# A change to a kernel

A Trainium2 kernel in Tile. Each change is traced through the code before it is run; then its result is given, and at the end why.

## The inputs

From the reference program:

~~~python
D_MODEL = 1024
BATCH = 1
SEQ = 512
DEPTH = 1
MIX_WIDTH = D_MODEL
RET_HEADS = 4
RET_DK = MIX_WIDTH // (2 * RET_HEADS)
RET_DV = MIX_WIDTH // (2 * RET_HEADS)
RET_WIDTH = RET_HEADS * RET_DV
RET_CHUNK = 128
DIFF_HEADS = 4
DIFF_DQK = MIX_WIDTH // (4 * DIFF_HEADS)
DIFF_DV = 2 * DIFF_DQK
DIFF_WIDTH = DIFF_HEADS * DIFF_DV
Q_BLOCK = 128
IN_SPLITS = [RET_HEADS * RET_DK, RET_HEADS * RET_DK, RET_WIDTH, RET_WIDTH,
             DIFF_HEADS * 2 * DIFF_DQK, DIFF_HEADS * 2 * DIFF_DQK, DIFF_WIDTH]
IN_COLS = sum(IN_SPLITS)
IN_OFFSETS = [int(o) for o in np.cumsum(IN_SPLITS)[:-1]]
PEER_HEADS = 8
PEER_TOPK = 16
N_KEYS = 128
N_EXPERTS = N_KEYS * N_KEYS
PEER_DQ = 256
PEER_TOKEN_BLOCK = 128
RMS_EPS = 1e-6
NEG_INF = -1e30
CHUNK = 64
EPS = 1e-6
N_HEADS_A = 8
N_KV_A = 2
HEAD_DIM = 64
ROT_DIM = HEAD_DIM // 4
ROPE_THETA = 500000.0
N_IDX_HEADS = 8
IDX_DIM = 32
IDX_ROT_DIM = IDX_DIM // 4
TOPK_MAX = 256
WIDTH_A = N_HEADS_A * HEAD_DIM
N_POOL_GROUPS = 4
def setup_inputs(seed=0):
    out = dict(first_inputs(seed))
    for name, value in second_inputs(seed + 1).items():
        if name != "x":
            out[name + "_2"] = value
    return out
def setup_inputs(seed=0):
    import zlib
    import numpy as np
    out = dict(_drawn_inputs(seed))
    spreads = {}
    factors = {'diff_lambda': 6.481,
     'diff_subln_g': 3.642,
     'norm_ffn_g': 3.312,
     'norm_g_2': 5.734,
     'merge_bias_2': 8.0,
     'q_norm_g_2': 8.0,
     'k_norm_g_2': 8.0}
    for name, (base, spread) in spreads.items():
        noise = np.random.default_rng([zlib.crc32(name.encode()), seed]).standard_normal(out[name].shape)
        drawn = base * np.exp(spread * noise) if base else spread * noise
        out[name] = __import__('jax').numpy.asarray(drawn.astype(out[name].dtype))
    for name, factor in factors.items():
        out[name] = (out[name] * factor).astype(out[name].dtype)
    return out
~~~

## The kernel

This version passes the check below. Parts that the changes do not touch are left out, as marked.

~~~python
from contextlib import ExitStack
import numpy as np
import concourse.bass as bass
import concourse.tile as tile
from concourse import mybir
F32 = mybir.dt.float32
F32R = mybir.dt.float32r
BF16 = mybir.dt.bfloat16
F16 = mybir.dt.float16
I32 = mybir.dt.int32
U32 = mybir.dt.uint32
AF = mybir.ActivationFunctionType
OP = mybir.AluOpType
AX = mybir.AxisListType
P = 128
D = 1024
T = 512
NT = T // P
# ... lines 19 to 23 left out
def shape_constants():
    r = np.arange(P, dtype=np.float64)
    d = np.arange(T, dtype=np.float64)
    parts = {"ident": np.eye(P)}
    ret = np.zeros((P, 4, NT, P))
    for h in range(4):
        lg = np.log1p(-np.exp2(-5.0 - h))
        for m in range(NT):
            rel = (NT - 1 - m) * P + r[None, :] - r[:, None]
            ret[:, h, m] = np.where(rel >= 0, np.exp(lg * np.maximum(rel, 0)), 0.0)
    parts["ret"] = ret.reshape(P, -1)
    dist = r[:, None] - (d[None, :] - (T - P))
    parts["ali"] = np.where(dist >= 0, -dist, NEG)
    parts["row"] = np.tile(np.arange(float(P)), (P, 1))
    half = r // 64
    parts["blk"] = np.where(half[None, :] <= half[:, None], 0.0, NEG)
    parts["iota"] = np.tile(np.arange(16.0), (P, 1))
    fa = np.float32(500000.0) ** (-np.arange(8, dtype=np.float32) / np.float32(8))
    fi = np.float32(500000.0) ** (-np.arange(4, dtype=np.float32) / np.float32(4))
    parts["freq"] = np.tile(np.concatenate([fa, fi]).astype(np.float32), (P, 1))
    cnt = np.stack([1.0 / np.minimum(np.arange(16) + 1, w) for w in (2, 4, 8, 16)])
    parts["icnt"] = np.tile(cnt.reshape(1, -1), (P, 1))
    at, out = {}, []
    n = 0
    for k, v in parts.items():
        v = np.asarray(v, np.float32)
        at[k] = (n, v.shape[1])
        n += v.shape[1]
        out.append(v)
    return np.ascontiguousarray(np.concatenate(out, axis=1)), at
def bcast_rows(ap, n):
    return bass.AP(tensor=ap.tensor, offset=ap.offset, ap=[[0, P], [1, n]])
class Net:
    def __init__(self, tc, ctx, a, const_at, dbg=None):
        self.tc, self.nc, self.ctx, self.a = tc, tc.nc, ctx, a
        self.dbg = dbg or {}
        self.const_at = const_at
        nc = self.nc
        pool = lambda name, bufs=1, **k: ctx.enter_context(tc.tile_pool(name=name, bufs=bufs, **k))
        self.keep = pool("keep")
        self.wk = pool("wk", 2)
# ... lines 65 to 78 stand in the diff
        self.nc.sync.dma_start(t, self.a["consts"][:, o:o + n])
        return t
    def row(self, pool, ap, n, name, **k):
        t = pool.tile([P, n], F32, name=name, **k)
        self.nc.sync.dma_start(t, bcast_rows(ap, n))
        return t
    def show(self, name, ap, idx=None):
        if name in self.dbg:
            o = self.a["dbg_" + name]
            self.nc.sync.dma_start(o if idx is None else o[idx], ap)
    def acc(self):
        return self.ps.tile([P, 512], F32, name="acc", bufs=4)
    def sc(self):
        return self.ps.tile([P, 512], F32, name="sc", bufs=2)
    def sa(self, i):
        return self.acc() if i % 2 else self.sc()
    def tr(self):
        return self.ps.tile([P, 4, P], F32, name="tr", bufs=2)
    def split(self, hi, lo, src, eng=None):
        self.nc.scalar.activation(hi, src, AF.Copy)
        (eng or self.nc.vector).tensor_tensor(lo, src, hi.bitcast(F32), OP.subtract)
    def rstd(self, ss, n, width):
        nc = self.nc
        ms = self.wk.tile([P, 16], F32, name="ms", bufs=3)
        nc.vector.tensor_scalar(ms[:, :n], ss, 1.0 / width, EPS, op0=OP.mult, op1=OP.add)
        r = self.wk.tile([P, 16], F32, name="rstd", bufs=3)
        nc.gpsimd.tensor_tensor(r[:, :n], ms[:, :n], self.half[:, :n], OP.pow)
        return r
    def norm(self, out, x, g, scratch=None):
        nc = self.nc
        ss = self.wk.tile([P, 1], F32, name="ss", bufs=3)
        nc.scalar.activation(out if scratch is None else scratch, x, AF.Square, accum_out=ss)
        r = self.rstd(ss, 1, D)
        nc.vector.scalar_tensor_tensor(out, x, r[:, :1], g, op0=OP.mult, op1=OP.mult)
    def tsplit(self, hl, src, k0, i):
        nc = self.nc
        for j in range(0, src.shape[1] // P, 4):
            p = self.tr()
            for c in range(4):
                nc.tensor.transpose(p[:, c, :], src[:, (j + c) * P:(j + c + 1) * P], self.ident)
            at = (slice(None), slice(k0 + j, k0 + j + 4), slice(i * P, (i + 1) * P))
            self.split(hl[0][at], hl[1][at], p)
    def pair(self, n):
        hi = self.tp.tile([P, 8, n * P], F32R, name="Thi", padded_shape=[P, 8, self.tpn * P])
        lo = self.tp.tile([P, 8, n * P], F32R, name="Tlo", padded_shape=[P, 8, self.tpn * P])
        return hi, lo
    def weights(self, w, c0, n, nk):
        nc = self.nc
        for kk in range(0, nk, 2):
            raw, hi, lo = self.blocks()
            v = lambda b: b[:, :2 * n].rearrange("p (a n) -> p a n", a=2)
            raw, hi, lo = v(raw), v(hi), v(lo)
            nc.sync.dma_start(raw, w[kk * P:(kk + 2) * P, c0:c0 + n].rearrange("(a p) n -> p a n", p=P))
            self.turn += 1
            self.split(hi, lo, raw, nc.gpsimd if self.turn % self.lo_of[1] < self.lo_of[0] else None)
# ... lines 134 to 136 left out
    def blocks(self):
        raw = self.ws.tile([P, D], F32, name="raw", bufs=self.nraw)
        hi = self.ws.tile([P, D], F32R, name="whi", bufs=3)
        lo = self.ws.tile([P, D], F32R, name="wlo", bufs=3)
        return raw, hi, lo
    def proj(self, hl, w, c0, n, nk, ntile, evac, k0=0):
        hi, lo = hl
        ps = [self.acc() for _ in range(ntile)]
        mm = self.nc.tensor.matmul
        for k, wh, wl in self.weights(w, c0, n, nk):
            for i in range(ntile):
                s = slice(i * P, (i + 1) * P)
                mm(ps[i][:, :n], hi[:, k0 + k, s], wh, start=k == 0, stop=False)
                mm(ps[i][:, :n], hi[:, k0 + k, s], wl, start=False, stop=False)
                mm(ps[i][:, :n], lo[:, k0 + k, s], wh, start=False, stop=k == nk - 1)
        for i in range(ntile):
            evac(i, ps[i][:, :n])
    def projT(self, hl, w, c0, ntile, dst, scales, pool):
# ... lines 155 to 157 left out
        mm = nc.tensor.matmul
        if ntile == 1:
            def evac(i, p):
                t = pool.tile([P, 512], F32, name="pjt")
                nc.scalar.activation(t, p, AF.Copy)
# ... lines 163 to 165 left out
                if len(set(scales)) == 1:
                    nc.scalar.activation(dst, q, AF.Copy, scale=scales[0])
                else:
                    for c in range(4):
                        nc.scalar.activation(dst[:, c, :], q[:, c, :], AF.Copy, scale=scales[c])
            self.proj(hl, w, c0, 512, 8, 1, evac)
            return
        ps = [self.acc() for _ in range(4)]
        for k, wh, wl in self.weights(w, c0, 512, 8):
            for c in range(4):
                s = slice(c * P, (c + 1) * P)
                mm(ps[c][:, :ncol], wh[:, s], hi[:, k, :], start=k == 0, stop=False)
                mm(ps[c][:, :ncol], wh[:, s], lo[:, k, :], start=False, stop=False)
                mm(ps[c][:, :ncol], wl[:, s], hi[:, k, :], start=False, stop=k == 7)
        for c in range(4):
            nc.scalar.activation(dst[:, c, :], ps[c][:, :ncol], AF.Copy, scale=scales[c])
    def mixer_setup(self, pool):
        nc, a = self.nc, self.a
        self.rmask = self.const(pool, "ret")
        self.abias = self.const(pool, "ali")
        self.rkT = pool.tile([P, 4, T], F32, name="rkT")
        self.dkT = pool.tile([P, 4, T], F32, name="dkT")
        self.rv = pool.tile([P, NT, 512], F32, name="rv")
        self.dv = pool.tile([P, NT, 512], F32, name="dv")
        gs = self.row(pool, a["diff_subln_g"], P, "g_sub")
        nc.vector.tensor_scalar(gs, gs, 1.0 - LI, None, op0=OP.mult)
        self.gs = gs
        lam = pool.tile([P, 4], F32, name="lam")
        with self.tc.tile_pool(name="lp", bufs=1) as lpp:
            lp = self.row(lpp, a["diff_lambda"], 256, "lp")
            scr = lpp.tile([P, 64], F32, name="scr")
            for i in range(2):
                nc.vector.scalar_tensor_tensor(scr, lp[:, 128 * i:128 * i + 64], 1.0,
                                               lp[:, 128 * i + 64:128 * i + 128], op0=OP.mult, op1=OP.mult,
                                               accum_out=lam[:, 2 + i:3 + i])
        nc.scalar.activation(lam[:, 2:4], lam[:, 2:4], AF.Exp)
        nc.vector.memset(lam[:, 0:1], 1.0)
        nc.vector.tensor_tensor(lam[:, 1:2], lam[:, 3:4], lam[:, 2:3], OP.subtract)
        nc.vector.tensor_scalar(lam[:, 1:2], lam[:, 1:2], -LI, None, op0=OP.add)
        self.lam = lam
    def mixer(self, ts):
        nc, tc = self.nc, self.tc
        w = self.a["w_in"][0]
        n = len(ts)
        t0 = ts[0]
        cols = slice(t0 * P, (t0 + n) * P)
# ... lines 212 to 218 stand in the diff
                self.tsplit(hl, h, 0, i)
            qT = mq.tile([P, 4, n * P], F32, name="rqT")
            sg = mq.tile([P, n, 512], F32, name="sg")
            dqT = mq.tile([P, 4, n * P], F32, name="dqT")
            def put(dst, i0=0, f=AF.Copy):
                return lambda i, p: nc.scalar.activation(dst[:, i0 + i, :], p, f)
            self.projT(hl, w, 0, n, qT, [1.0] * 4, mw)
            self.projT(hl, w, 512, n, self.rkT[:, :, cols], [P ** -0.5] * 4, mw)
            self.proj(hl, w, 1024, 512, 8, n, put(self.rv, t0))
            self.proj(hl, w, 1536, 512, 8, n, put(sg, 0, AF.Silu))
            self.projT(hl, w, 2048, n, dqT, [64 ** -0.5 / s for s in slopes], mw)
            self.projT(hl, w, 2560, n, self.dkT[:, :, cols], [1.0] * 4, mw)
            self.proj(hl, w, 3072, 512, 8, n, put(self.dv, t0))
            hl = self.pair(n)
            for i, t in enumerate(ts):
                mix = mw.tile([P, D], F32, name="mix", bufs=1)
                qs = slice(i * P, (i + 1) * P)
                w_ = (t + 1) * P
                o = self.acc()
                for h in range(4):
                    s = self.sa(h)
# ... lines 240 to 248 left out
                o = self.acc()
                for h in range(4):
                    pe = []
                    sm = mw.tile([P, 2], F32, name="sm", bufs=3)
                    for p in range(2):
                        s = self.sa(p)
                        r = slice(64 * p, 64 * p + 64)
                        nc.tensor.matmul(s[:, :w_], dqT[r, h, qs], self.dkT[r, h, :w_], start=True, stop=True)
                        pe.append(self.expo(mw, s[:, :w_], self.abias[:, T - w_:T], w_, sm[:, p:p + 1], f"p{p}", slopes[h], 2 - p))
# ... lines 258 to 260 left out
                    nc.vector.scalar_tensor_tensor(pe[0], pe[1], sm[:, 1:2], pe[0], op0=OP.mult, op1=OP.add)
# ... lines 262 to 266 left out
                self.show("mix", mix, slice(t * P, (t + 1) * P))
                self.tsplit(hl, mix, 0, i)
            for c in (0, 512):
                def add(i, p):
                    x = self.xs[ts[i]][:, c:c + 512]
                    nc.vector.tensor_tensor(x, p, x, OP.add)
                self.proj(hl, self.a["w_out"][0], c, 512, 8, n, add)
            for t in ts:
                self.show("x1", self.xs[t], slice(t * P, (t + 1) * P))
    def expo(self, pool, s, bias, n, sm, name, scale=1.0, bufs=2):
# ... lines 277 to 279 left out
        nc.vector.tensor_tensor_reduce(e, s, bias, -scale, -GONE, OP.add, OP.min, accum_out=mx)
        nc.scalar.activation(e, e, AF.Exp, bias=mx, scale=-1.0, accum_out=sm)
        return e
    def transposed(self, pool, src, n):
        nc = self.nc
        p = self.tr()
        for j in range(n):
            nc.tensor.transpose(p[:, j, :], src[:, j * P:(j + 1) * P], self.ident)
        t = pool.tile([P, n, P], F32, name="aT", padded_shape=[P, 4, P])
        nc.scalar.activation(t, p[:, :n, :], AF.Copy)
        return t
    def headnorm(self, o, scale, dst):
        nc = self.nc
        ss = self.wk.tile([P, 4], F32, name="hss", bufs=3)
        for h in range(4):
            s = slice(h * P, (h + 1) * P)
            nc.scalar.activation(dst[:, s], o[:, s], AF.Square, accum_out=ss[:, h:h + 1])
        r = self.rstd(ss, 4, P)
        for h in range(4):
            s = slice(h * P, (h + 1) * P)
            nc.vector.scalar_tensor_tensor(dst[:, s], o[:, s], r[:, h:h + 1], scale(h), op0=OP.mult, op1=OP.mult)
    def top16(self, pool, v, ix, src, n):
        nc = self.nc
        w = pool.tile([P, n], F32, name=f"top{n}")
        nc.vector.max(v[:, 0:8], src)
        nc.vector.max_index(ix[:, 0:8], v[:, 0:8], src)
        nc.vector.match_replace(w, v[:, 0:8], src, GONE)
        nc.vector.max(v[:, 8:16], w)
        nc.vector.max_index(ix[:, 8:16], v[:, 8:16], w)
    def select_setup(self, pool):
        nc = self.nc
        iota = self.const(pool, "iota")
        self.iota = pool.tile([P, 16], BF16, name="iotab")
        nc.vector.tensor_copy(self.iota, iota)
        self.skT = pool.tile([P, 16, P], F32, name="skT")
        with self.tc.tile_pool(name="skp", bufs=2) as skp:
            for j in range(0, 16, 4):
                sk = skp.tile([P, 4, P], F32, name="sk")
                nc.sync.dma_start(sk, self.a["peer_subkeys"][0, j // 2:j // 2 + 2].rearrange("h p k d -> k (h p) d"))
                p = self.tr()
                for i in range(4):
                    nc.tensor.transpose(p[:, i, :], sk[:, i, :], self.ident)
                nc.scalar.activation(self.skT[:, j:j + 4, :], p, AF.Copy)
    def scores(self, ts, sp, sw):
# ... lines 324 to 340 stand in the diff
            self.projT(hl, a["peer_wq"][0], b * 512, n, qT, [1.0] * 4, sw)
            for i, t in enumerate(ts):
                p = self.sc()
                for j in range(4):
                    nc.tensor.matmul(p[:, j * P:(j + 1) * P], qT[:, j, i * P:(i + 1) * P],
                                     self.skT[:, 4 * b + j, :], start=True, stop=True)
                nc.scalar.activation(self.s[t][:, 4 * b:4 * b + 4, :].rearrange("p a b -> p (a b)"), p, AF.Copy)
        return hl
    def select(self, t, sw, idx):
        nc = self.nc
        full = [P, 8, 16, 16]
        flat = lambda x: x.rearrange("p a b -> p (a b)")
        v = sw.tile([P, 8, 2, 16], F32, name="v")
        ix = sw.tile([P, 8, 2, 16], U32, name="ix")
        for h in range(8):
            for q in range(2):
                self.top16(sw, v[:, h, q, :], ix[:, h, q, :], self.s[t][:, 2 * h + q, :], P)
        cand = sw.tile([P, 8, 136], F32, name="cand", bufs=1)
        nc.vector.tensor_tensor(cand[:, :, 0:128].rearrange("p h (a b) -> p h a b", b=16),
                                v[:, :, 0, 0:8, None].to_broadcast([P, 8, 8, 16]),
                                v[:, :, 1, None, :].to_broadcast([P, 8, 8, 16]), OP.add)
        nc.vector.tensor_tensor(cand[:, :, 128:136], v[:, :, 0, 8:16],
                                v[:, :, 1, 0:1].to_broadcast([P, 8, 8]), OP.add)
        cv = sw.tile([P, 8, 16], F32, name="cv")
        ci = sw.tile([P, 8, 16], U32, name="ci")
        for h in range(8):
            self.top16(sw, cv[:, h, :], ci[:, h, :], cand[:, h], 136)
        ixb = sw.tile([P, 8, 2, 16], BF16, name="ixb", bufs=1)
        nc.vector.tensor_copy(ixb, ix)
        cu = sw.tile([P, 3, 8, 16], U32, name="cu", bufs=1)
# ... lines 371 to 373 left out
        cf = sw.tile([P, 3, 8, 16], F32, name="cf", bufs=1)
        nc.vector.tensor_copy(cf, cu)
        ab = sw.tile([P, 2, 8, 16], BF16, name="ab", bufs=1)
        d = sw.tile([P, 8, 16], F32, name="d", bufs=1)
        nc.vector.scalar_tensor_tensor(flat(d), flat(cf[:, 2]), -120.0, flat(cf[:, 0]), op0=OP.add, op1=OP.subtract)
        nc.vector.scalar_tensor_tensor(flat(d), flat(cf[:, 2]), 127.5, flat(d), op0=OP.is_gt, op1=OP.mult)
        nc.vector.tensor_tensor(ab[:, 0], cf[:, 0], d, OP.add)
        nc.vector.scalar_tensor_tensor(flat(ab[:, 1]), flat(cf[:, 2]), 127.5, flat(cf[:, 1]), op0=OP.is_lt, op1=OP.mult)
        fnd = sw.tile([P, 3, 8, 16], F32, name="fnd", bufs=1)
        for q in range(2):
            oh = sw.tile([P, 8, 16, 16], BF16, name="oh", bufs=1)
            nc.vector.tensor_tensor(oh, ab[:, q, :, :, None].to_broadcast(full),
                                    self.iota[:, None, None, :].to_broadcast(full), OP.is_equal)
            nc.vector.tensor_tensor(oh, oh, ixb[:, :, q, None, :].to_broadcast(full), OP.mult)
            nc.vector.tensor_reduce(fnd[:, q], oh, AX.X, OP.add)
        gw = self.ga.tile([P, 8, 16], F32, name=f"gw{t}", bufs=1) if t in GATHER else fnd[:, 2]
        sm = sw.tile([P, 8], F32, name="gsm")
        f3 = [P, 8, 16]
        nc.vector.tensor_tensor(gw, cv, cv[:, :, 0:1].to_broadcast(f3), OP.subtract)
        nc.scalar.activation(gw, gw, AF.Exp)
        nc.vector.tensor_reduce(sm, gw, AX.X, OP.add)
        nc.vector.reciprocal(sm, sm)
        nc.vector.tensor_tensor(gw, gw, sm[:, :, None].to_broadcast(f3), OP.mult)
        self.show("gw", flat(gw), slice(t * P, (t + 1) * P))
        if t in GATHER:
            ei = self.ga.tile([P, P], I32, name=f"ei{t}", bufs=1)
            nc.vector.scalar_tensor_tensor(ei, flat(fnd[:, 0]), 128.0, flat(fnd[:, 1]), op0=OP.mult, op1=OP.add)
            self.ei[t], self.gw[t] = ei, flat(gw)
        else:
            p = self.tr()
            for j in range(3):
                nc.tensor.transpose(p[:, j, :], flat(fnd[:, j]), self.ident)
            o = DENSE.index(t) * P
# ... lines 407 to 511 stand in the diff
        nc.sync.dma_start(pi, a["positions_2"][0].rearrange("(n p) -> p n", p=P))
        freq = self.const(pool, "freq")
        pf = pool.tile([P, NT], F32, name="pf")
        nc.vector.tensor_copy(pf, pi)
        full = [P, NT, 12]
        ang = pool.tile(full, F32, name="ang")
        nc.vector.tensor_tensor(ang, pf[:, :, None].to_broadcast(full), freq[:, None, :].to_broadcast(full), OP.mult)
        k = pool.tile(full, F32, name="kk")
        magic = 1.5 * 2.0 ** 23
        nc.vector.tensor_scalar(k, ang, 1.0 / TWO_PI, magic, op0=OP.mult, op1=OP.add)
        nc.vector.tensor_scalar(k, k, -magic, None, op0=OP.add)
        c1 = 6.28125
        c2 = round((TWO_PI - c1) * 2 ** 19) / 2 ** 19
        c3 = TWO_PI - c1 - c2
        for c in (c1, c2, c3):
            nc.vector.scalar_tensor_tensor(ang, k, -c, ang, op0=OP.mult, op1=OP.add)
        lim = 3.1415925
        sin = pool.tile(full, F32, name="sin")
        cos = pool.tile(full, F32, name="cos")
        nc.vector.tensor_scalar(sin, ang, lim, -lim, op0=OP.min, op1=OP.max)
        nc.vector.tensor_scalar(cos, ang, float(np.pi / 2), None, op0=OP.add)
        nc.vector.tensor_scalar(k, cos, float(np.pi), -TWO_PI, op0=OP.is_gt, op1=OP.mult)
        nc.vector.tensor_tensor(cos, cos, k, OP.add)
# ... lines 535 to 538 left out
    def rope(self, pool, x, n, half, cos, sin):
# ... lines 540 to 549 left out
        nc.vector.tensor_tensor(t2, w[:, 2], w[:, 3], OP.add)
    def second_setup(self, pool):
        nc, a = self.nc, self.a
        self.cos, self.sin = self.rope_tables(pool)
        self.psc = self.row(pool, a["pool_scale_2"], 512, "psc")
        gqk = pool.tile([P, 2, 64], F32, name="gqk")
        nc.sync.dma_start(gqk[:, 0], bcast_rows(a["q_norm_g_2"], 64))
        nc.sync.dma_start(gqk[:, 1], bcast_rows(a["k_norm_g_2"], 64))
        nc.vector.tensor_scalar(gqk[:, 0], gqk[:, 0], 64 ** -0.5, None, op0=OP.mult)
        self.gqk = gqk
        self.blk = self.const(pool, "blk")
        self.icnt = self.const(pool, "icnt")
        self.pw = pool.tile([P, 4, P], F32, name="pw")
        nc.sync.dma_start(self.pw, a["pool_w_2"][0].rearrange("g c d -> c g d"))
        self.kT = pool.tile([P, T], F32, name="kT2")
        self.kiT = pool.tile([P, T], F32, name="kiT")
        self.vn = pool.tile([P, NT, P], F32, name="vn")
        self.tail = pool.tile([P, 4, 16], F32, name="tail")
        nc.gpsimd.memset(self.tail, 0.0)
    def second(self, ts, bp, bw):
        nc, a = self.nc, self.a
        w = a["w_in_2"][0]
        n = len(ts)
# ... lines 573 to 584 stand in the diff
            self.tsplit(hl, h, 0, i)
        wide = 16 + ncol
        qk = bp.tile([P, n, 640], F32, name="qk", padded_shape=[P, 2, 640])
        qi = bp.tile([P, n, 296], F32, name="qi", padded_shape=[P, 2, 296])
        za = bp.tile([P, n, 512], F32, name="za", padded_shape=[P, 2, 512])
        zb = bp.tile([P, n, 512], F32, name="zb", padded_shape=[P, 2, 512])
        uT = bp.tile([P, 4, wide], F32, name="uT", padded_shape=[P, 4, 16 + 2 * P])
        G = bp.tile([P, n, 2 * D], F32, name="G", padded_shape=[P, 2, 2 * D])
        def put_q(i, p):
            nc.scalar.activation(qk[:, i, 0:512], p, AF.Copy)
        def put_kv(i, p):
            nc.scalar.activation(qk[:, i, 512:640], p[:, 0:128], AF.Copy)
            nc.vector.tensor_copy(self.vn[:, ts[i], :], p[:, 128:256])
            nc.vector.tensor_copy(qi[:, i, 0:20], p[:, 256:276])
        def put_qi(i, p):
            nc.scalar.activation(qi[:, i, 20:296], p, AF.Copy)
        self.proj(hl, w, 0, 512, 8, n, put_q)
        self.proj(hl, w, 512, 276, 8, n, put_kv)
        self.proj(hl, w, 788, 276, 8, n, put_qi)
        qT = bp.tile([P, 4, ncol], F32, name="qT2", padded_shape=[P, 4, 2 * P])
        qiT = bp.tile([P, 2, ncol], F32, name="qiT", padded_shape=[P, 2, 2 * P])
        for i, t in enumerate(ts):
# ... lines 607 to 610 left out
            nc.vector.tensor_reduce(ss, sq, AX.X, OP.add)
# ... lines 612 to 626 left out
            nc.scalar.activation(qT[:, :, i * P:(i + 1) * P], p, AF.Copy)
# ... lines 628 to 632 left out
            nc.scalar.activation(self.kT[:, t * P:(t + 1) * P], p[:, 0, :], AF.Copy)
            nc.scalar.activation(qiT[:, :, i * P:(i + 1) * P], p[:, 1:3, :], AF.Copy)
            nc.scalar.activation(self.kiT[:, t * P:(t + 1) * P], p[:, 3, :], AF.Copy)
# ... lines 636 to 645 left out
        for b in range(4):
            mb = self.row(bw, a["merge_bias_2"][0, b // 2, (b % 2) * 512:], 512, "mb")
            def put_g(i, p):
                d = G[:, i, b * 512:(b + 1) * 512]
                nc.vector.tensor_tensor(d, p, mb, OP.add)
                nc.scalar.activation(d, d, AF.Sigmoid)
            self.proj(hl, w, 2600 + b * 512, 512, 8, n, put_g)
        hl = self.pair(n)
        for i, t in enumerate(ts):
            av = self.attend(t, i, qT, qiT, qi[:, i, 288:296], za[:, i, :], bw)
            self.show("a2", av, slice(t * P, (t + 1) * P))
            self.tsplit(hl, av, 0, i)
        pl = self.pooled(uT, t0, ncol, bw)
        for i, t in enumerate(ts):
            p = self.sc()
# ... lines 661 to 664 left out
            self.show("b2", bv, slice(t * P, (t + 1) * P))
            self.tsplit(hl, bv, 4, i)
        for c in (0, 512):
            def put_a(i, p):
                d = G[:, i, c:c + 512]
                nc.vector.tensor_tensor(d, p, d, OP.mult)
            def put_b(i, p):
                d, o = G[:, i, D + c:D + c + 512], G[:, i, c:c + 512]
                nc.vector.tensor_tensor(d, p, d, OP.mult)
                nc.vector.tensor_tensor(o, o, d, OP.add)
            self.proj(hl, a["w_branch_a_2"][0], c, 512, 4, n, put_a)
            self.proj(hl, a["w_branch_b_2"][0], c, 512, 4, n, put_b, k0=4)
        hl = self.pair(n)
        for i in range(n):
            self.tsplit(hl, G[:, i, 0:D], 0, i)
        for c in (0, 512):
            def put_o(i, p):
                o = bw.tile([P, 512], F32, name="o")
                nc.vector.tensor_tensor(o, p, self.xs[ts[i]][:, c:c + 512], OP.add)
                nc.sync.dma_start(a["out"][0, ts[i] * P:(ts[i] + 1) * P, c:c + 512], o)
            self.proj(hl, a["w_out_2"][0], c, 512, 8, n, put_o)
    def attend(self, t, i, qT, qiT, wi, za, pool):
# ... lines 687 to 690 left out
        else:
            isc = pool.tile([P, n], F32, name="isc", padded_shape=[P, T], bufs=1)
            for h in range(8):
                r = slice(32 * (h % 4), 32 * (h % 4) + 32)
                s = self.sc()
# ... lines 696 to 700 left out
                else:
                    nc.vector.scalar_tensor_tensor(isc, rl, wi[:, h:h + 1], isc, op0=OP.mult, op1=OP.add)
            nc.vector.tensor_tensor(isc[:, n - P:n], isc[:, n - P:n], self.blk, OP.add)
            for _ in range(16):
# ... lines 705 to 709 left out
        o = self.acc()
        sm = pool.tile([P, 8], F32, name="asm")
        for h in range(8):
            r = slice(64 * (h // 4), 64 * (h // 4) + 64)
            s = self.sc()
# ... lines 715 to 722 left out
        for h in range(8):
            s = slice(h * 64, (h + 1) * 64)
            nc.vector.scalar_tensor_tensor(av[:, s], o[:, s], sm[:, h:h + 1], za[:, s], op0=OP.mult, op1=OP.mult)
        return av
    def pooled(self, uT, t0, ncol, pool):
        nc = self.nc
        res = pool.tile([P, 4, ncol], F32, name="pl", bufs=1, padded_shape=[P, 4, 2 * P])
        wide = 16 + ncol
        for c in range(4):
            u = uT[:, c, :]
            w = 2 << c
            cur, lead = u, 0
            for step in range(c + 1):
                sh = 1 << step
                nx = pool.tile([P, wide], F32, name="psum_", padded_shape=[P, 16 + 2 * P])
                lead += sh
                nc.vector.tensor_tensor(nx[:, lead:], cur[:, lead:], cur[:, lead - sh:wide - sh], OP.add)
                cur = nx
            nc.vector.scalar_tensor_tensor(res[:, c, :], cur[:, 16:], 1.0 / w, u[:, 16:], op0=OP.mult, op1=OP.subtract)
            if t0 == 0:
                f = pool.tile([P, 16], F32, name="pfirst")
                nc.vector.tensor_tensor(f, cur[:, 16:32], self.icnt[:, c * 16:(c + 1) * 16], OP.mult)
# ... lines 745 to 755 stand in the diff
GROUPS = [[0, 1], [2], [3]]
# ... lines 757 to 809 stand in the diff
def kernel(**inputs):
    import concourse.bacc as _bacc
    from concourse.bass_utils import run_bass_kernel_spmd as _run
    nc = _bacc.Bacc("TRN2", target_bir_lowering=False, num_devices=1)
    consts, const_at = shape_constants()
    arrays, a = {}, {}
    for name in _INS:
        v = np.ascontiguousarray(inputs[name])
        arrays["in_" + name] = v
        a[name] = nc.dram_tensor("in_" + name, v.shape, mybir.dt.from_np(v.dtype), kind="ExternalInput").ap()
# ... lines 820 to 826 stand in the diff
~~~

## The check

Each version is built for the chip and then run in the instruction-level simulator with its race detector on. The run must end, and the outputs must be finite and agree with the reference within bounds. A version can fail by a data race, a semaphore race, a deadlock, NaN or inf, wrong values, a read of memory that it has not written, or a refusal by the build. The simulator fills memory that was never written with NaN and refuses most reads of bytes that still belong to an earlier tile. Tile gives a tile its slot at its first write; tiles of one tag take their slots in the order in which the code first writes them, while other ready work may be reordered; a deadlock over slots is found when the kernel is built.

## Change 1, to the kernel above

~~~diff
--- before.py
+++ after.py
@@ -65,14 +65,17 @@
         self.ps = pool("ps", 1, space=bass.MemoryType.PSUM)
         self.dram = pool("dram", 1, space=bass.MemoryType.DRAM)
         self.ident = self.const(self.keep, "ident")
-        self.xs, self.ei, self.gw, self.xn, self.s = {}, {}, {}, {}, {}
-        for t in range(NT):
-            xt = self.keep.tile([P, D], F32, name=f"x{t}")
-            nc.sync.dma_start(xt, a["x"][0, t * P:(t + 1) * P, :])
-            self.xs[t] = xt
+        self.xs, self.ei, self.gw, self.s = {}, {}, {}, {}
+        self.xd = [self.dram.tile([P, D], F32, name=f"xd{t}") for t in range(NT)]
+        self.xnd = {t: self.dram.tile([P, D], F32, name=f"xnd{t}") for t in GATHER}
         self.half = self.keep.tile([P, 16], F32, name="half")
         nc.gpsimd.memset(self.half, -0.5)
         self.turn = 0
+    def load(self, pool, ts, src):
+        for t in ts:
+            xt = pool.tile([P, D], F32, name=f"x{t % 2}" if pool is not self.xe else f"x{t}")
+            self.nc.sync.dma_start(xt, src(t))
+            self.xs[t] = xt
     def const(self, pool, name):
         o, n = self.const_at[name]
         t = pool.tile([P, n], F32, name="c_" + name)
@@ -212,7 +215,8 @@
         slopes = [2.0 ** (-8.0 * (h + 1) / 4) for h in range(4)]
         with tc.tile_pool(name="mq", bufs=1) as mq, tc.tile_pool(name="mw", bufs=2) as mw:
             hl = self.pair(n)
-            g = self.row(self.wk, self.a["norm_mix_g"], D, "grow", bufs=1)
+            self.load(self.xe, ts, lambda t: self.a["x"][0, t * P:(t + 1) * P, :])
+            g = self.row(self.ws, self.a["norm_mix_g"], D, "grow", bufs=1)
             for i, t in enumerate(ts):
                 h = mw.tile([P, D], F32, name="mix", bufs=1)
                 self.norm(h, self.xs[t], g)
@@ -324,17 +328,16 @@
         nc, a, tc = self.nc, self.a, self.tc
         n = len(ts)
         hl = self.pair(n)
-        g = self.row(self.wk, a["norm_ffn_g"], D, "grow", bufs=1)
+        g = self.row(self.ws, a["norm_ffn_g"], D, "grow", bufs=1)
         for i, t in enumerate(ts):
-            if t in GATHER:
-                xn = self.ga.tile([P, D], F32, name=f"xn{t}", bufs=1)
-                self.xn[t] = xn
-            else:
-                xn = sw.tile([P, D], F32, name="xnt", bufs=1)
+            xn = sw.tile([P, D], F32, name="xnt", bufs=1)
             self.norm(xn, self.xs[t], g)
             self.tsplit(hl, xn, 0, i)
+            if t in GATHER:
+                nc.sync.dma_start(self.xnd[t], xn)
+            nc.sync.dma_start(self.xd[t], self.xs[t])
         for t in ts:
-            st = (self.late if t == 3 else sp).tile([P, 16, P], F32, name=f"s{t}", bufs=1)
+            st = sp.tile([P, 16, P], F32, name=f"s{t}", bufs=1)
             self.s[t] = st
         for b in range(4):
             qT = sw.tile([P, 4, n * P], F32, name="pqT")
@@ -407,105 +410,116 @@
             nc.scalar.activation(idx[:, :, o:o + P], p[:, 0:3, :], AF.Copy)
     def gather(self, t):
         nc, a = self.nc, self.a
-        ei, gw, xn, x = self.ei[t], self.gw[t], self.xn[t], self.xs[t]
+        ei, gw = self.ei[t], self.gw[t]
         act = self.ga.tile([P, P], F32, name="act")
-        n = 32
-        for b in range(0, P, n):
-            s = slice(b, b + n)
-            for k in range(b, b + n):
-                r = self.fetch(a["peer_u"][0], ei, k)
-                nc.vector.scalar_tensor_tensor(r, r, 1.0, xn, op0=OP.mult, op1=OP.mult, accum_out=act[:, k:k + 1])
-            nc.scalar.activation(act[:, s], act[:, s], AF.Gelu)
-            nc.vector.tensor_tensor(act[:, s], act[:, s], gw[:, s], OP.mult)
-            for k in range(b, b + n):
-                r = self.fetch(a["peer_v"][0], ei, k)
-                nc.vector.scalar_tensor_tensor(x, r, act[:, k:k + 1], x, op0=OP.mult, op1=OP.add)
+        xn = self.ga.tile([P, D], F32, name="gx", bufs=1)
+        nc.sync.dma_start(xn, self.xnd[t])
+        for k in range(P):
+            r = self.fetch(a["peer_u"][0], ei, k)
+            nc.vector.scalar_tensor_tensor(r, r, 1.0, xn, op0=OP.mult, op1=OP.mult, accum_out=act[:, k:k + 1])
+        nc.scalar.activation(act, act, AF.Gelu)
+        nc.vector.tensor_tensor(act, act, gw, OP.mult)
+        x = self.ga.tile([P, D], F32, name="gx", bufs=1)
+        nc.sync.dma_start(x, self.xd[t])
+        for k in range(P):
+            r = self.fetch(a["peer_v"][0], ei, k)
+            nc.vector.scalar_tensor_tensor(x, r, act[:, k:k + 1], x, op0=OP.mult, op1=OP.add)
+        nc.sync.dma_start(self.xd[t], x)
         self.show("x2", x, slice(t * P, (t + 1) * P))
     def fetch(self, src, ei, k):
         r = self.ga.tile([P, D], F32, name="rows", bufs=ROWS)
         self.nc.gpsimd.indirect_dma_start(out=r, out_offset=None, in_=src,
                                           in_offset=bass.IndirectOffsetOnAxis(ap=ei[:, k:k + 1], axis=0))
         return r
-    def spread(self, idx, gd):
-        nc, tc = self.nc, self.tc
-        with tc.tile_pool(name="gb", bufs=2) as gb:
-            row = self.const(gb, "row")
-            for c in range(gd.shape[0]):
-                G = gb.tile([P, P, CH], F32, name="G")
-                for t in range(0, CH, 4):
-                    p = self.acc()
-                    for i in range(4):
-                        u = c * CH + t + i
-                        i1, i2, g = (idx[:, q, u:u + 1] for q in range(3))
-                        B = gb.tile([P, P], F32, name="B", bufs=4)
-                        A = gb.tile([P, P], F32, name="A", bufs=4)
-                        (nc.gpsimd if u % 3 == 0 else nc.vector).tensor_scalar(B, row, i2, None, op0=OP.is_equal)
-                        nc.vector.tensor_scalar(A, row, i1, g, op0=OP.is_equal, op1=OP.mult)
-                        nc.tensor.matmul(p[:, i * P:(i + 1) * P], B, A, start=True, stop=True)
-                    nc.scalar.activation(G[:, :, t:t + 4].rearrange("p a t -> p t a"),
-                                         p.rearrange("p (t a) -> p t a", t=4), AF.Copy)
-                nc.sync.dma_start(gd[c], G)
-    def dense(self, ts, hl, gd, dn):
+    def onehot(self, eng, out, row, i, g=None):
+        if g is None:
+            eng.tensor_scalar(out, row, i, None, op0=OP.is_equal)
+        else:
+            eng.tensor_scalar(out, row, i, g, op0=OP.is_equal, op1=OP.mult)
+    def spread(self, idx, sa, sb, gb):
+        nc = self.nc
+        row = self.const(gb, "row")
+        for t in range(0, sa.shape[2], 4):
+            p = self.acc()
+            for i in range(4):
+                u = t + i
+                i1, i2, g = (idx[:, q, u:u + 1] for q in range(3))
+                B = gb.tile([P, P], F32, name="B", bufs=3)
+                A = gb.tile([P, P], F32, name="A", bufs=3)
+                self.onehot(nc.gpsimd if u % 3 == 0 else nc.vector, B, row, i2)
+                self.onehot(nc.vector, A, row, i1, g)
+                nc.tensor.matmul(p[:, i * P:(i + 1) * P], B, A, start=True, stop=True)
+            g = p.rearrange("p (t a) -> p a t", t=4)
+            d = sa[:, :, t:t + 4]
+            nc.vector.tensor_tensor(d, d, g[:, 0:EARLY, :], OP.mult)
+            nc.scalar.activation(sb[:, :, t:t + 4], g[:, EARLY:, :], AF.Copy)
+    def halves(self, name):
+        return [self.st.tile([P, 512], F32R, name=name, bufs=HALF) for _ in range(2)]
+    def up(self, e, hl, nt, dst):
+        nc = self.nc
+        mm = nc.tensor.matmul
+        xh, xl = hl
+        u = self.st.tile([P, D], F32, name="raw", bufs=RAW)
+        nc.sync.dma_start(u, self.a["peer_u"][0, e * P:(e + 1) * P, :])
+        h = self.sc()
+        for f in range(2):
+            uh = self.st.tile([P, 4, P], F32R, name="uh", bufs=HALF)
+            ul = self.st.tile([P, 4, P], F32R, name="ul", bufs=HALF)
+            self.tsplit((uh, ul), u[:, f * 512:(f + 1) * 512], 0, 0)
+            for k in range(4):
+                x = 4 * f + k
+                mm(h[:, :nt], uh[:, k, :], xh[:, x, 0:nt], start=x == 0, stop=False)
+                mm(h[:, :nt], uh[:, k, :], xl[:, x, 0:nt], start=False, stop=False)
+                mm(h[:, :nt], ul[:, k, :], xh[:, x, 0:nt], start=False, stop=x == 7)
+        nc.scalar.activation(dst, h[:, :nt], AF.Gelu)
+    def dense(self, ts, hl, sa, sb, dn):
         nc, a = self.nc, self.a
         n = len(ts)
         nt = n * P
         mm = nc.tensor.matmul
-        xh, xl = hl
-        W, V, G = {}, {}, {}
-        def up(e):
-            u = dn.tile([P, D], F32, name="u", bufs=RAW)
-            nc.sync.dma_start(u, a["peer_u"][0, e * P:(e + 1) * P, :])
-            uh = dn.tile([P, 8, P], F32R, name="uh")
-            ul = dn.tile([P, 8, P], F32R, name="ul")
-            self.tsplit((uh, ul), u, 0, 0)
-            h = self.sc()
-            for k in range(8):
-                mm(h[:, :nt], uh[:, k, :], xh[:, k, 0:nt], start=k == 0, stop=False)
-                mm(h[:, :nt], uh[:, k, :], xl[:, k, 0:nt], start=False, stop=False)
-                mm(h[:, :nt], ul[:, k, :], xh[:, k, 0:nt], start=False, stop=k == 7)
-            W[e] = dn.tile([P, nt], F32, name="w", bufs=AHEAD)
-            nc.scalar.activation(W[e], h[:, :nt], AF.Gelu)
+        slot = lambda e: sa[:, e, :] if e < EARLY else sb[:, e - EARLY, :]
+        def later(e):
+            w = dn.tile([P, nt], F32, name="w")
+            self.up(e, hl, nt, w)
+            nc.vector.tensor_tensor(slot(e), slot(e), w, OP.mult)
+        V = {}
         def vp(e):
-            v = dn.tile([P, D], F32, name="v", bufs=RAWV)
-            vh = dn.tile([P, D], F32R, name="vh", bufs=VB)
-            vl = dn.tile([P, D], F32R, name="vl", bufs=VB)
+            v = self.st.tile([P, D], F32, name="raw", bufs=RAW)
             nc.sync.dma_start(v, a["peer_v"][0, e * P:(e + 1) * P, :])
-            self.split(vh, vl, v, nc.gpsimd if e % VLO[1] < VLO[0] else None)
-            V[e] = vh, vl
+            V[e] = []
+            for c in range(2):
+                vh = self.st.tile([P, 512], F32R, name="vh", bufs=VH)
+                vl = self.st.tile([P, 512], F32R, name="vl", bufs=VH)
+                self.split(vh, vl, v[:, c * 512:(c + 1) * 512], nc.gpsimd if e % VLO[1] < VLO[0] else None)
+                V[e].append((vh, vl))
         def op(e):
-            if e % 4 == 0:
-                G[0] = dn.tile([P, nt // CH, 4, CH], F32, name="gt")
-                nc.sync.dma_start(G[0].rearrange("p c a t -> p c (a t)"),
-                                  gd[:, :, e:e + 4, :].rearrange("c p a t -> p c (a t)"))
-            w, (vh, vl) = W.pop(e), V.pop(e)
             wh = dn.tile([P, nt], F32R, name="wh")
             wl = dn.tile([P, nt], F32R, name="wl")
-            w3 = w.rearrange("p (c t) -> p c t", t=CH)
-            nc.vector.tensor_tensor(w3, w3, G[0][:, :, e % 4, :], OP.mult)
-            self.split(wh, wl, w)
-            for i in range(n):
-                s = slice(i * P, (i + 1) * P)
-                for c in range(2):
-                    d = slice(c * 512, (c + 1) * 512)
-                    mm(o[i][c], wh[:, s], vh[:, d], start=e == 0, stop=False)
-                    mm(o[i][c], wh[:, s], vl[:, d], start=False, stop=False)
-                    mm(o[i][c], wl[:, s], vh[:, d], start=False, stop=e == P - 1)
-        for e in range(AHEAD - 1):
-            up(e)
-        for e in range(VB - 1):
-            vp(e)
+            self.split(wh, wl, slot(e))
+            for c, (vh, vl) in enumerate(V.pop(e)):
+                for i in range(n):
+                    s = slice(i * P, (i + 1) * P)
+                    mm(o[i][c], wh[:, s], vh, start=e == 0, stop=False)
+                    mm(o[i][c], wh[:, s], vl, start=False, stop=False)
+                    mm(o[i][c], wl[:, s], vh, start=False, stop=e == P - 1)
         o = [[self.acc() for _ in range(2)] for _ in range(n)]
+        done = EARLY
+        vp(0)
         for e in range(P):
+            if e + 1 < P:
+                vp(e + 1)
             op(e)
-            if e + VB - 1 < P:
-                vp(e + VB - 1)
-            if e + AHEAD - 1 < P:
-                up(e + AHEAD - 1)
+            while done < P and done - EARLY < (e + 1) * (P - EARLY) / LASTUP:
+                later(done)
+                done += 1
         for i, t in enumerate(ts):
+            x = self.st.tile([P, D], F32, name="raw", bufs=RAW)
+            nc.sync.dma_start(x, self.xd[t])
             for c in range(2):
-                x = self.xs[t][:, c * 512:(c + 1) * 512]
-                nc.vector.tensor_tensor(x, o[i][c], x, OP.add)
-            self.show("x2", self.xs[t], slice(t * P, (t + 1) * P))
+                h = x[:, c * 512:(c + 1) * 512]
+                nc.vector.tensor_tensor(h, o[i][c], h, OP.add)
+            nc.sync.dma_start(self.xd[t], x)
+            self.show("x2", x, slice(t * P, (t + 1) * P))
     def rope_tables(self, pool):
         nc, a = self.nc, self.a
         pi = pool.tile([P, NT], I32, name="pi")
@@ -573,12 +587,13 @@
         t0 = ts[0]
         ncol = n * P
         hl = self.pair(n)
-        g_fin = self.row(self.wk, a["final_norm_g"], D, "grow", bufs=1)
+        self.load(bp, ts, lambda t: self.xd[t])
+        g_fin = self.row(self.ws, a["final_norm_g"], D, "grow", bufs=1)
         h = bw.tile([P, D], F32, name="h2", bufs=1)
         for t in ts:
             self.norm(self.xs[t], self.xs[t], g_fin, scratch=h)
             self.show("xf", self.xs[t], slice(t * P, (t + 1) * P))
-        g_2 = self.row(self.wk, a["norm_g_2"], D, "grow", bufs=1)
+        g_2 = self.row(self.ws, a["norm_g_2"], D, "grow", bufs=1)
         for i, t in enumerate(ts):
             h = bw.tile([P, D], F32, name="h2", bufs=1)
             self.norm(h, self.xs[t], g_2)
@@ -745,11 +760,11 @@
                 nc.vector.tensor_tensor(res[:, c, 0:16], f, u[:, 16:32], OP.subtract)
         return res
 ROWS = 4
-RAW = 4
-RAWV = 3
-AHEAD = 7
-VB = 3
-CH = 32
+RAW = 3
+HALF = 2
+VH = 3
+EARLY = 48
+LASTUP = 120
 VLO = (1, 1)
 DENSE = [1, 2]
 GATHER = [0, 3]
@@ -757,53 +772,57 @@
 def build(tc, a, const_at, dbg=None, parts=("mixer", "peer", "second")):
     with ExitStack() as ctx:
         n = Net(tc, ctx, a, const_at, dbg)
-        right = ctx.enter_context(ExitStack())
         pool = lambda name, bufs=1, **k: tc.tile_pool(name=name, bufs=bufs, **k)
-        n.ga = n.ga0 = right.enter_context(pool("ga", 2, side="right"))
-        if "peer" in parts:
-            first(n, parts, pool, right)
+        with pool("ga", 2, side="right") as n.ga:
+            first(n, parts, pool)
         if "second" in parts:
+            n.xe = None
             n.tpn, n.nraw = 2, 4
             with pool("tp2") as n.tp, pool("ws2") as n.ws, pool("b2") as b2, pool("bp") as bp, pool("bw", 2) as bw:
                 n.second_setup(b2)
                 for ts in GROUPS:
                     n.second(ts, bp, bw)
-def first(n, parts, pool, right):
+def first(n, parts, pool):
     n.tpn, n.nraw = 3, 5
-    with pool("tp1") as n.tp:
-        with ExitStack() as early:
-            n.ws = early.enter_context(pool("ws1"))
-            sk = early.enter_context(pool("sk"))
+    nd = len(DENSE) * P
+    with ExitStack() as right:
+        with pool("xe") as n.xe, pool("tp1") as n.tp, pool("ws1") as n.ws, pool("sk") as sk:
+            n.select_setup(sk)
             with pool("b1") as b1:
                 n.mixer_setup(b1)
-                n.select_setup(sk)
-                if "mixer" in parts:
-                    n.mixer([0])
+                n.mixer([0])
                 with pool("sp") as sp, pool("se", 2) as se:
                     with pool("sw", 2) as sw:
                         n.scores([0], sp, sw)
                     n.select(0, se, None)
-                if "mixer" in parts:
-                    n.mixer([1, 2, 3])
-            n.ga = right.enter_context(pool("gl", side="right"))
-            late = ExitStack()
-            n.late = late.enter_context(pool("late", side="right"))
-            idx = n.late.tile([P, 3, len(DENSE) * P], F32, name="idx")
-            with pool("sp") as sp, pool("se", 2) as se:
-                with pool("sw", 2) as sw:
-                    hl = n.scores([1, 2, 3], sp, sw)
-                for t in DENSE:
+                n.mixer([1, 2, 3])
+            hd = right.enter_context(pool("hd", side="right"))
+            dh = [hd.tile([P, 8, nd], F32R, name=f"dh{i}") for i in range(2)]
+            picks = right.enter_context(ExitStack())
+            idx = picks.enter_context(pool("idx", side="right")).tile([P, 3, nd], F32, name="idx")
+            keys = ExitStack()
+            late = keys.enter_context(pool("late", side="right"))
+            with pool("sw", 2) as sw:
+                hl = n.scores([1, 2, 3], late, sw)
+            for d, h in zip(dh, hl):
+                n.nc.gpsimd.tensor_copy(d, h[:, :, 0:nd])
+        with pool("st") as n.st, pool("sa") as sap:
+            sa = sap.tile([P, EARLY, nd], F32, name="sa")
+            with pool("se", 2) as se:
+                for t in DENSE + [3]:
                     n.select(t, se, idx)
-        gd = n.dram.tile([len(DENSE) * P // CH, P, P, CH], F32, name="gd")
-        with pool("dn", 2) as dn:
-            n.spread(idx, gd)
-            n.dense(DENSE, hl, gd, dn)
-            with pool("se", 2) as se:
-                n.select(3, se, idx)
-            late.close()
-            n.ga = n.ga0
-            for t in GATHER:
-                n.gather(t)
+            for e in range(EARLY):
+                n.up(e, dh, nd, sa[:, e, :])
+            keys.close()
+            with pool("sb") as sbp:
+                sb = sbp.tile([P, P - EARLY, nd], F32, name="sb")
+                with pool("gb", 2) as gb:
+                    n.spread(idx, sa, sb, gb)
+                picks.close()
+                with pool("dn", 2) as dn:
+                    n.dense(DENSE, dh, sa, sb, dn)
+        for t in GATHER:
+            n.gather(t)
 _INS = ["x", "norm_mix_g", "w_in", "diff_lambda", "diff_subln_g", "w_out", "norm_ffn_g", "peer_wq", "peer_subkeys",
         "peer_u", "peer_v", "final_norm_g", "positions_2", "norm_g_2", "w_in_2", "merge_bias_2", "q_norm_g_2",
         "k_norm_g_2", "pool_w_2", "pool_scale_2", "w_branch_a_2", "w_branch_b_2", "w_out_2"]
@@ -820,7 +839,7 @@
     arrays["consts"] = consts
     a["consts"] = nc.dram_tensor("consts", consts.shape, F32, kind="ExternalInput").ap()
     a["out"] = nc.dram_tensor("out", (1, T, D), F32, kind="ExternalOutput").ap()
-    with tile.TileContext(nc) as tc:
+    with tile.TileContext(nc, schedule_with_timeline_sim=True) as tc:
         build(tc, a, const_at)
     r = _run(nc, [arrays], core_ids=[0])
     return r.results[0]["out"]
~~~

### Trace

1. The diff, hunk by hunk.
- `Net.__init__`: the x tiles leave `keep`. DRAM tiles `xd`, `xnd` and a `load` helper come in.
- `mixer`: loads x into `xe`; `grow` moves to `ws`.
- `scores`: `xn` is always `xnt` in `sw`; DMAs to `xnd` and `xd`; all `s{t}` go in the passed pool.
- `gather`: tag `gx` holds xn, then x; the result goes to `xd`.
- `spread`, `up`, `dense`: SBUF `sa`/`sb` replace DRAM `gd`. Tags in `st` are `raw` 3, `uh`/`ul` 2, `vh`/`vl` 3.
- `second`: loads x from `xd`.
- Constants, `build` and `first`: new pool nesting, with `sk` closed before the selects of tiles 1, 2 and 3. `TileContext` gains a flag.

2. x through DRAM. `mixer` loads x0 to x3 into `xe` and adds into them. `scores` writes `self.xd[t]` from `self.xs[t]` for t=0 and then 1, 2, 3, so every `xd` is written. `xnd` is written for 0 and 3. `gather` reads both and rewrites `xd[t]`, and `dense` rewrites 1 and 2. They are tiles, so Tile orders the accesses. In `second`, `n.xe = None` gives names x0,x1 / x0 / x1 with one slot each; the groups read in order. Closed.

3. `gx`, one slot. xn's last reader is the k=127 up product. The write of x waits for it, and x's consumers come after. `act` is filled over 128 columns before Gelu. No cycle.

4. `vh`/`vl`, three slots with two tiles per e. Can `vp(1)` hang before `op(0)`? vp(0) takes slots 0 and 1, vp(1) c=0 takes slot 2, and vp(1) c=1 needs slot 0. Slot 0 frees after op(0)'s c=0 matmuls. These need `wh`, `wl` and o[0][0], o[1][0], all free of vp(1). op(0) is other ready work and may be placed first. The middle trip e=60 is the same, because `for c, (vh, vl)` is the outer loop. At e=127 no vp follows. `raw`: each v is released by its own second split, so the delay passes through.

5. PSUM. `acc` 4 + `sc` 2 + `tr` 2 is eight banks. `dense` holds four `acc`; `up` uses `sc` and `tr`; `spread` has finished with `acc`. Each group in `p` of `spread` is a single matmul with start=True on its own columns, so no partial sum is lost. In `dense` each o tile has its own bank. Closed.

6. `sa` values. `up(e)` writes e=0..47 and `spread` multiplies every t column (0..252 by 4) by G. `sb` is written over the same columns, then `later(e)` multiplies it. Is slot 48 ready before op(48)? After op(0) the bound is 80/120=0.67, so one `later` runs; after op(47) it is 32, so done is 80. All 80 are done by e=119. Order holds. The `spread` multiply has one PSUM input and one SBUF input, as VectorE allows. GpSimd's `tensor_copy` of `dh` is SBUF to SBUF, columns 0:256 being tiles 1 and 2.

7. Space at the widest points, in bytes. `st` 32768, `sa` 49152, `sb` 81920: 163840. `ga`: rows 16384, gx 4096, act 1024, gw/ei 2048: 23552. `hd` 16384. keep and wk about 1152. With `dn` 6144 the sum is 211072. With `gb` 4096 and idx 3072 it is 212096. The Trainium skill's SBUF page gives about 208 KiB usable (212992). Both fit on the printed lines; small tags in left-out lines are unseen. The right-side closes run late, idx, hd, which is stack order.

8. Objects living in closed pools. `select_setup(sk)` puts `self.iota = pool.tile([P, 16], BF16, name="iotab")` in `sk`. The new `with pool("xe") ... pool("sk") as sk:` ends after the `dh` copies. Then `n.select(t, se, idx)` runs for 1, 2 and 3, and reads `self.iota[:, None, None, :]`. `skT` is read only in `scores`, inside the block. So iota is read after its pool closed, and the question is who takes its bytes.

9. Left-side offsets above `wk`, before the close: `xe` 16 KiB, `tp1` 24, `ws1` 20+12+12+4=48, so `sk` starts at 88 KiB and iotab sits about 64 bytes further. After the close: `st` 32 KiB, `sa` 48, so `se` starts at 80 KiB. Its tags in order are v 2, ix 2, top128 1, then `cand` 4.25 KiB, from 85 to 89.25. iotab lies under `cand`. Even with another tag order, `se` covers 80 to about 102 KiB, all of it select's own working tiles.

10. The earlier version also read iota late, in `select(3)` after `early` had closed. There `sk` started 44 KiB above `tp1`'s end, beneath `dn` (about 87 KiB), with `se` above `dn`. select(3) needed no dn tile, so it could be scheduled first and the dn tiles made to wait for iota's release, which depends on all accessors. That escape explains the passing state.

11. The same rule now. The first `cand` needs iotab's bytes. iotab's release depends on all its accessors, including the `OP.is_equal` reads in select(1), (2) and (3). Select(1)'s read needs `ab`, which comes from `ci` and so from `cand`. `cand` waits for the release, the release waits for that read, and the read waits for `cand`. No reordering helps. If the release instead ignored the later readers, `cand` would overwrite iota and the read would hit another tile's bytes, a fault of the other kind.

12. Weighing. The step 4 slots and the step 7 space are tight but close. The iota lifetime fails on every schedule. The forecast is a slot and address cycle found at build time, with a read of another tile's bytes as the second possibility.

Verdict before the run: it deadlocks (chance of passing: 13 in 100).

### Result

The version deadlocked.

~~~text
DeadlockException: Deadlock detected!
Tile raw_4363 (needed by I-4364, InstDMACopy from kernel.py::463) is waiting for a slot of tag 'raw' (without tag= or offset=, a tile's tag is its name) of pool 'st' (bufs=3); all of that tag's slots are held by raw_4225, raw_4271, raw_4317.
Tile gx_17039 (needed by I-17040, InstDMACopy from kernel.py::423) is waiting for a slot of tag 'gx' (without tag= or offset=, a tile's tag is its name) of pool 'ga' (bufs=1); all of that tag's slots are held by gx_16395.
If the tiles on a line above must be live at the same time, raise bufs= for their tag or give some of them another tag.
  line 842, in kernel: with tile.TileContext(nc, schedule_with_timeline_sim=True) as tc:
~~~

## Trying a fix

Steps 8 to 11 found this: `self.iota` lies in closed `sk` beneath `se`. Select(1) stalls before its `tr` write, so the `up` calls behind it keep raw_4225, raw_4271 and raw_4317 while raw_4363 waits; gx_17039 waits for gx_16395 in `gather`, likely a consequence. `iotab` needs a lasting pool.

~~~diff
--- before.py
+++ after.py
@@ -314,5 +314,5 @@
         nc = self.nc
         iota = self.const(pool, "iota")
-        self.iota = pool.tile([P, 16], BF16, name="iotab")
+        self.iota = self.keep.tile([P, 16], BF16, name="iotab")
         nc.vector.tensor_copy(self.iota, iota)
         self.skT = pool.tile([P, 16, P], F32, name="skT")
~~~

`keep` stays open over every select, so no `se` tile needs the bytes of `iotab` and the cycle opens. `skT` and the float constant are read only while `sk` is open. The 32 extra bytes raise the widest sum from 212096 to 212128, below about 212,800, with unseen small tags as a risk. The tight `vh` and `vl` slots and the waiting `gx` could still show a second fault. Chance of passing: 77 in 100.

The patched version passed the check.

The run confirms that the build orders the program and the check passes; the patched version was not run on a chip. It does not show which `se` tile was blocked, nor that `gx` waited only behind select. The patch cures the fault for the check: `iotab` outlives its readers and no wait is added. It gives up 32 bytes of `keep` for the whole build and no part of the change. Pool `ga`, open over every select, would also serve.

## Why change 1 failed

The deciding rule is that a new pool on the bytes of a released pool waits by default for all of that pool's users, late readers included. It comes from the description of Tile, not from the message. Before the change, select(1) and (2) ran while `sk` was open, and only select(3) came later, with its own `se` tiles above `dn`, clear of `iotab`. The `gx` that holds the slot is likely the `xn` of gather(3), whose `ei[3]` never comes.

On a chip. The build stops while the instructions are being ordered, so no program exists and nothing reaches a chip.

The trace in hindsight. Steps 8, 9 and 11 decided it and hold. The sums in steps 7 and 9 recount the same. Of the two outcomes that step 11 left open, the build gave the deadlock. Choosing `cand` rests on tag order inside a pool, which no run shows. Step 10's account of why select(3) could go first is an inference, not run separately. Steps 3 and 4 closed `gx` and `raw`, and the patched version passed with both as they stood; the trace did not draw the link by which they queue behind select. Step 7 left small unseen tags open; the space of the patched version, 32 bytes more in `keep`, was accepted.

To carry over. When a change moves the end of a pool, list every tile kept on `self` from that pool, find its last reader, and check whether a tile that this reader waits for, through data or through the order of slots, now lies in a pool over bytes of the closed pool.
